# A change to a kernel

A Trainium2 kernel in raw Bass. Each change is traced through the code before it is run; then its result is given, and at the end why.

## The inputs

From the reference program:

~~~python
D_MODEL = 2048
BATCH = 1
SEQ = 512
DEPTH = 1
DEC_BATCH = 8
DEC_SEQ = 4
PAST_LEN = 4096
PAGE_SIZE = 128
N_META = 16
H_A = 4
DH_A = 128
D_A = H_A * DH_A
H_IDX = 16
D_IDX = 64
TOPK_MAX = 256
N_BUCKETS = 32
MAX_DIST = 128
Q_BLOCK = 128
H_B = 12
P_B = 64
D_B = H_B * P_B
N_B = 128
G_B = 2
CONV_W = 4
CONV_B = D_B + 2 * G_B * N_B
H_C = 6
DK_C = 128
DV_C = 128
D_C = H_C * DV_C
CONV_C = 2 * H_C * DK_C + H_C * DV_C
D_MIX = D_A + D_B + D_C
D_FF = 4 * D_MODEL
CHUNK = 64
EPS = 1e-6
ATTN_SCALE = DH_A ** -0.5
IDX_SCALE = (H_IDX * D_IDX) ** -0.5
SPLIT_SIZES = (D_A, D_A, D_A, H_IDX * D_IDX, D_IDX, H_IDX, D_B, CONV_B, H_B, CONV_C, D_C, H_C, H_C)
N_IN = sum(SPLIT_SIZES)
kernel_name = "hybrid_dsa_ssd_gdn_decode_step"
~~~

The reference program's inputs, by name, type and shape:

~~~text
x_prompt: float32 [1, 512, 2048]
x_sample: float32 [8, 4, 2048]
cache_k: float32 [1, 320, 128, 4, 128]
cache_v: float32 [1, 320, 128, 4, 128]
cache_kidx: float32 [1, 320, 128, 64]
page_table: int32 [8, 32]
state_ssm_conv: float32 [1, 8, 3, 1280]
state_ssm: float32 [1, 8, 12, 64, 128]
state_gdn_conv: float32 [1, 8, 3, 2304]
state_gdn: float32 [1, 8, 6, 128, 128]
meta_tokens: float32 [16, 2048]
rel_bias: float32 [32, 4]
norm_mix: float32 [1, 2048]
w_in: float32 [1, 2048, 7784]
q_norm: float32 [1, 128]
k_norm: float32 [1, 128]
ssm_conv_w: float32 [1, 4, 1280]
ssm_conv_b: float32 [1, 1280]
ssm_dt_bias: float32 [1, 12]
ssm_A_log: float32 [1, 12]
ssm_D: float32 [1, 12]
ssm_norm: float32 [1, 768]
gdn_conv_w: float32 [1, 4, 2304]
gdn_dt_bias: float32 [1, 6]
gdn_A_log: float32 [1, 6]
gdn_norm: float32 [1, 128]
w_out: float32 [1, 2048, 2048]
norm_mlp: float32 [1, 2048]
w_up: float32 [1, 2048, 8192]
w_down: float32 [1, 8192, 2048]
~~~

## The kernel

This version passes the check below. Parts that the changes do not touch are left out, as marked.

~~~python
from collections import namedtuple
from contextlib import ExitStack
import numpy as np
import concourse.bass as bass
from concourse import mybir
F32 = mybir.dt.float32
U32 = mybir.dt.uint32
I32 = mybir.dt.int32
ALU = mybir.AluOpType
ACT = mybir.ActivationFunctionType
AX = mybir.AxisListType
AP = bass.AP
P = 128
D = 2048
KT = D // P
SEQ, META = 512, 16
TP = SEQ + META
DB, DT = 8, 4
TS = DB * DT
TOK = TP + TS
HALF = TOK // 2
NT = [128, 128, 128, 128, TOK - 512]
TAIL = NT[4]
TAILP = TP - 512
HA, DH = 4, 128
DA = HA * DH
HI, DI = 16, 64
# ... lines 28 to 123 left out
class LoadAndNorm:
    def __init__(self, nc, dram, sb):
        self.nc, self.dram, self.sb = nc, dram, sb
    def enter(self, ctx, stage, ps):
        sem = lambda n: ctx.enter_context(self.nc.semaphore(f"ln_{n}"))
        sbuf = lambda n, s: ctx.enter_context(self.nc.sbuf_tensor(f"ln_{n}", s, F32))
# ... lines 130 to 138 left out
    def x_tok(self, i):
        if i < 3:
            return self.first3[:, i, :]
        flat = (self.stage if i == 3 else self.tile)[:, :, :].rearrange("p a b -> p (a b)")
# ... lines 143 to 180 left out
        h, sb = self.sb["h"], self.sb
# ... lines 182 to 198 left out
    def turn_out(self, dve):
        for i in range(5):
            for g in range(4):
                n = 4 * i + g
                dve.wait_ge(self.turned, n + 1)
                src = self.turn_ps[n % 4][:, :].rearrange("p (k t) -> p k t", k=4)[:, :, 0:NT[i]]
# ... lines 205 to 238 left out
class ConvAhead:
    def __init__(self, nc, dram, sb, first_load):
        self.nc, self.dram, self.sb, self.at = nc, dram, sb, first_load + DIRECT[0]
    def enter(self, ctx, stored, staged):
        sem = lambda n: ctx.enter_context(self.nc.semaphore(f"ca_{n}"))
        sbuf = lambda n, s: ctx.enter_context(self.nc.sbuf_tensor(f"ca_{n}", s, F32))
# ... lines 245 to 320 left out
    def finish(self, act, job):
# ... lines 322 to 328 left out
        src = AP(tensor=own.tensor, offset=own.offset, ap=[list(own.ap[0]), [7, DB], [1, DT]])
# ... lines 330 to 340 left out
        self.raw_in, self.hi_ready, self.split = (
            [ctx.enter_context(nc.semaphore(f"{tag}_{n}{q}")) for q in range(PARTS)] for n in ("raw_in", "hi_ready", "split"))
# ... lines 343 to 346 left out
def fetch_half(sp, dram, sb, ld, q, done):
    at, half = 0, ld.kn // PARTS
    for col, width in ld.segs:
        k0 = ld.k0 + half * q
        src = dram["w_in"][0, P * k0:P * (k0 + half), col:col + width]
# ... lines 352 to 354 left out
def project_in(nc, dram, sb, plan, tag, banks, side=None, front=None, ahead=None, weights=None, fetched=0, after=None):
    h, ring, raw = sb["h"], sb["w_ring"], sb["w_raw"]
    loads = loads_of(plan)
    N = len(loads)
    with ExitStack() as ctx:
        sem = lambda n: ctx.enter_context(nc.semaphore(f"{tag}_{n}"))
        stage = after.stage if after else ctx.enter_context(nc.sbuf_tensor(f"{tag}_stage", [P, 4, CH], F32))
        ps = [ctx.enter_context(nc.psum_tensor(f"{tag}_ps{n}", [P, CH], F32)) for n in range(banks)]
        weights = weights or Weights(ctx, nc, tag)
        raw_in, hi_ready, split = weights.raw_in, weights.hi_ready, weights.split
# ... lines 365 to 407 left out
        def low(eng, n):
            slot_free(eng, n)
            for q in range(PARTS):
                eng.wait_ge(raw_in[q], arrived(n))
                eng.wait_ge(hi_ready[q], n + 1)
                eng.tensor_tensor(f32r(ring[:, n % 2, 1, half_of(q, n)]), raw[:, q, whole(q, n)],
                                  ring[:, n % 2, 0, half_of(q, n)], ALU.subtract).then_inc(split[q], 1)
# ... lines 415 to 497 left out
        def _(act):
            def high(n):
                slot_free(act, n)
                for q in range(PARTS):
                    act.wait_ge(raw_in[q], arrived(n))
                    act.activation(f32r(ring[:, n % 2, 0, half_of(q, n)]), raw[:, q, whole(q, n)], ACT.Copy
                                   ).then_inc(hi_ready[q], 1)
# ... lines 505 to 600 left out
        self.eng, self.sem, self.n = eng, sem, 0
# ... lines 602 to 611 left out
def convolve(nc, dram, consts, sb):
    with ExitStack() as ctx:
        sem = lambda n: ctx.enter_context(nc.semaphore(n))
        sbuf = lambda n, s: ctx.enter_context(nc.sbuf_tensor(n, s, F32))
# ... lines 616 to 624 left out
        small = [ctx.enter_context(nc.psum_tensor(f"conv_small{n}", [P, P], F32)) for n in range(2)]
# ... lines 626 to 635 left out
        before = lambda at: sum(f in nth for f in strips[0:at])
# ... lines 637 to 645 left out
        raw, bias, alog = sbuf("g_raw", [P, 5, 24]), sbuf("g_bias", [P, 18]), sbuf("g_alog", [P, 18])
# ... lines 647 to 652 left out
        ps = ctx.enter_context(nc.psum_tensor("g_ps", [P, 5, 36], F32))
        pe_ps = ctx.enter_context(nc.psum_tensor("g_el", [P, 13, 18], F32))
        g_par_in, cleared, raw_in, g_chain, exp_u, ln_w, exp_b, rate_ready, g_ready, sums, cums, done = (
            sem(f"g_{n}") for n in ("par_in", "cleared", "raw_in", "chain", "exp_u", "ln_w", "exp_b", "rate_ready",
                                    "g_ready", "sums", "cums", "done"))
        za, wr, sq_ready, summed, root, wend_out = (sem(f"g_{n}") for n in ("za", "wr", "sq_ready", "summed", "root", "wend_out"))
# ... lines 659 to 721 left out
        def _(act):
            def silu(f):
# ... lines 724 to 729 left out
                src = AP(tensor=own.tensor, offset=own.offset, ap=[list(own.ap[0]), [7, DB], [1, DT]])
# ... lines 731 to 906 left out
def scans(nc, dram, consts, sb):
    with ExitStack() as ctx:
        sem = lambda n: ctx.enter_context(nc.semaphore(f"sc_{n}"))
        sbuf = lambda n, s: ctx.enter_context(nc.sbuf_tensor(f"sc_{n}", s, F32))
# ... lines 911 to 913 left out
        flat = lambda ps: ps[:, :, :].rearrange("p a b -> p (a b)")
# ... lines 915 to 1307 left out
        part = slice(384 * k, 384 * (k + 1))
# ... lines 1309 to 1314 left out
def scans_tail(nc, dram, sb):
    with ExitStack() as ctx:
        sem = lambda n: ctx.enter_context(nc.semaphore(f"tl_{n}"))
        sbuf = lambda n, s: ctx.enter_context(nc.sbuf_tensor(f"tl_{n}", s, F32))
# ... lines 1319 to 1322 left out
        flat = lambda ps: ps[:, :, :].rearrange("p a b -> p (a b)")
# ... lines 1324 to 1382 left out
        def _(pool):
# ... lines 1384 to 1420 left out
            for z in range(2):
                part = slice(PB * z, PB * (z + 1))
                src = sb["el"][part, 5:13, 0:12].rearrange("p b (q r) -> p q b r", r=2)[:, :, :, z]
# ... lines 1424 to 1711 left out
def gate_and_norm(nc, dram, sb):
    with ExitStack() as ctx:
        sem = lambda n: ctx.enter_context(nc.semaphore(f"gn_{n}"))
        mix, ss, yb, yc = sb["mix"], sb["gate_ss"], sb["y_ssd"], sb["y_gdn"]
        n, z, z_tail, sq = TAIL, sb["z"], sb["tm"][0:TAIL, 0, :], sb["sT"][0:TAIL, :]
        st_smp = sb["tm"][:, 2:4, :].rearrange("p i c -> p (i c)")[:, 0:DB * DBm].rearrange("p (b h e) -> p b h e", b=DB, h=HC)
        ps = [ctx.enter_context(nc.psum_tensor(f"gn_ps{n}", [P, 4, P], F32)) for n in range(8)]
# ... lines 1719 to 1783 left out
        def _(pe):
            for i in range(5):
# ... lines 1786 to 1788 left out
                for g in range(3):
# ... lines 1790 to 1792 left out
                    for x in range(4):
                        f = 4 * g + x
                        src = (yb if f < 6 else yc)[0:m, i, P * (f % 6):P * (f % 6 + 1)]
                        last = pe.transpose(ps[c % 8][:, x, 0:m], src, sb["ident"][0:m, 0:m])
                    last.then_inc(s["turned"], 1)
KB = 12
UNITS = D // P
# ... lines 1800 to 1805 stand in the diff
    due = [next(stream, None) for stream in streams]
    while any(at is not None for at in due):
        who = min((at, n) for n, at in enumerate(due) if at is not None)[1]
# ... lines 1809 to 1815 left out
def highs_at(n):
    return 9.0 if n == 1 else unit_at(n - 1) + 1.0
def logits_at(i, h):
# ... lines 1819 to 1824 stand in the diff
        sbuf = lambda n, s: ctx.enter_context(nc.sbuf_tensor(f"ao_{n}", s, F32))
        psum = lambda n: ctx.enter_context(nc.psum_tensor(f"ao_{n}", [P, CH], F32))
        att, qz = sbuf("att", [P, 9, TOK]), sbuf("qz", [P, 8, 2, TP])
        qT, kT, kiT = att[:, 0:HA, :], att[:, HA:2 * HA, :], att[:, 2 * HA, :]
        v_tok, wi, toe, causal = sbuf("v_tok", [P, 5, DA]), sbuf("wi", [P, 5, HI]), sbuf("toe", [P, HA, 640]), sbuf("causal", [P, P])
        qi4, wq, sel, selw = sbuf("qi4", [P, P]), sbuf("wq", [P, 2]), sbuf("sel", [P, META]), sbuf("selw", [P, 2, META])
# ... lines 1831 to 1838 stand in the diff
        ring, raw = (sb["ao_ring0"], sbuf("ring1", [P, 2, UW])), sb["ao_raw"]
        s_ps, t_ps, o_bank = [psum("s0"), psum("s1")], psum("t"), psum("o")
        o_ps = o_bank[:, :].rearrange("p (h d) -> p h d", h=HA)
        w_ps = [psum(f"w{n}") for n in range(4)]
        names = ("par_in", "wi_in", "wq_in", "ki_in", "chain", "copied", "w_scaled",
                 "qi4_ready", "blank",
                 "relu_out", "acc", "mask_ready", "bm_ready", "lg_ready", "lg_out", "exp_ready", "p_ready", "p_turned",
                 "pT_out", "pv", "o_out", "score", "sums_out",
# ... lines 1847 to 1852 stand in the diff
        f32r = lambda ap: ap.bitcast(F32R)
        rows, keys = [P, P, P, P, TAILP], [P * (i + 1) for i in range(4)] + [TP]
        blocks = lambda i: [(P * b, min(P, keys[i] - P * b)) for b in range(i + 1)]
        relus = lambda i, h: HI * (i - 1) + h
        half_of = lambda q: slice(UW // PARTS * q, UW // PARTS * (q + 1))
        WIDE = TP // 2
        wide = ((0, slice(0, WIDE)), (1, slice(WIDE, TP)))
# ... lines 1860 to 1871 left out
        def freed(eng, use):
# ... lines 1873 to 1875 left out
            if kind == "i":
                eng.wait_ge(s["relu_out"], relus(i, h) + 1)
            elif kind == "w":
                eng.wait_ge(s["relu_out"], relus(4, 0) + 2 * h + 2)
            elif kind == "s":
                eng.wait_ge(s["sums_out"], 1)
            else:
                eng.wait_ge(s["lg_out"], HA * i + h + 1)
# ... lines 1884 to 1886 left out
        def slot_free(eng, n):
            if n >= 2:
                eng.wait_ge(s["product"], 2 * (n - 1))
        block = ctx.enter_context(nc.Block())
        @block.sync
        def _(sp):
            new = dram["projN"]
            flat = lambda name: (dram[name].rearrange("a b t h d -> (a b t) (h d)") if len(dram[name].shape) == 5
# ... lines 1895 to 1897 left out
            def weights():
                for n in range(1, UNITS):
                    yield unit_at(n - 2) + 4 if n > 2 else 5.0 * (n - 1)
                    for q in range(PARTS):
                        sp.wait_ge(split[q], n)
                        sp.dma_start(raw[:, q, :].rearrange("p (k w) -> p k w", k=KB // PARTS),
                                     w_rows[q][:, :, P * n:P * (n + 1)]).then_inc(raw_in[q], 16)
# ... lines 1905 to 1923 left out
            def skewed(cols, done):
                skew = dram["skew"]
                for h in range(HA):
                    src = AP(tensor=skew.tensor, offset=skew[h].offset + 127 + cols.start, ap=[[767, P], [1, cols.stop - cols.start]])
                    sp.dma_start(toe[:, h, cols], src).then_inc(done, 16)
            def value_rows(i, done):
                tok = slice(P * i, P * i + NT[i])
                sp.dma_start(v_tok[0:NT[i], i, :], new[tok, N_V:N_V + DA]).then_inc(done, 16)
# ... lines 1932 to 1938 left out
            def late_inputs():
                queries(1)
                heads_of_att(slice(P, TOK), qk_in[1])
# ... lines 1942 to 1945 left out
            def tail_weights():
                yield 17.0
                for hh in range(8):
                    sp.dma_start(wq[META * hh:META * (hh + 1), :], new[512:TP, N_WI + 2 * hh:N_WI + 2 * hh + 2]
                                 ).then_inc(s["wq_in"], 16)
            def inputs():
                yield 80.0
# ... lines 1953 to 1958 stand in the diff
                        yield unit_at(n - 3) + 5
                        sp.wait_ge(s["added"], 2 * (n - 3))
                        sp.dma_start(x_t[:, n - 4, META:], xin[:, n % 4, :]).then_inc(x_out[n % 4], 16)
                    if n < UNITS:
                        yield (4.0, 4.1, 6.0, 6.1)[n] if n < 4 else unit_at(n - 3) + 8
                        if n >= 4:
                            sp.wait_ge(x_out[n % 4], 16 * (n // 4))
                        if n == 0:
# ... lines 1967 to 1976 stand in the diff
        def _(pe):
            def weights():
                for n in range(UNITS):
                    for k in range(KB):
# ... lines 1981 to 1987 left out
                        for a, b in ((0, 0), (0, 1), (1, 0)):
                            w = f32r(ring[n % 2][:, a, P * k:P * (k + 1)])
                            for half in range(2):
                                first, last = k == 0 and a == b == 0, k == KB - 1 and a == 1
                                if first and n >= 2:
                                    pe.wait_ge(s["added"], 2 * (n - 2) + half + 1)
# ... lines 1994 to 2163 left out
                        dve.tensor_tensor(dst, dst, w_ps[2 * (n % 2) + half][:, 0:HM], ALU.add).then_inc(s["added"], 1)
# ... lines 2165 to 2219 left out
                dve.tensor_copy(outT[:, :, P * i:P * i + rows[i]], o_ps[:, :, 0:rows[i]]).then_inc(s["o_out"], 1)
# ... lines 2221 to 2305 left out
class SampleKeys:
    GR, AHEAD, NG = 8, 4, PAST // 1024
    def __init__(self, nc, ctx, early, dram, consts, sb):
        self.nc, self.dram, self.consts, self.sb = nc, dram, consts, sb
        sem = lambda n: ctx.enter_context(nc.semaphore(f"sk_{n}"))
        sbuf = lambda n, s, t=F32: early.enter_context(nc.sbuf_tensor(f"sk_{n}", s, t, side="right"))
        part = lambda at, n: sb["early"][:, 512 * at:512 * (at + n)]
        self.raw = [part(n, 1) for n in range(self.AHEAD)]
# ... lines 2314 to 2318 left out
        self.stage = early.enter_context(nc.sbuf_tensor("pi_stage", [P, 4, CH], F32, side="right"))
# ... lines 2320 to 2329 left out
        s, sb, dram = self.s, self.sb, self.dram
# ... lines 2331 to 2343 left out
    def queries(self, sp, staged):
        for n in range(4):
            sp.wait_ge(self.stored[n], 16 * ((staged - n + 3) // 4))
        src = self.dram["projT"][0:(HI - 2) * DI, TP:TOK].rearrange("(h d) t -> d h t", d=DI)
# ... lines 2348 to 2355 left out
        s, sb = self.s, self.sb
# ... lines 2357 to 2429 left out
def sample_scores(nc, dram, consts, sb, keys, weights, loads):
    with ExitStack() as ctx:
        sem = lambda n: ctx.enter_context(nc.semaphore(f"ss_{n}"))
        sbuf = lambda n, s, t=F32: ctx.enter_context(nc.sbuf_tensor(f"ss_{n}", s, t))
# ... lines 2434 to 2442 left out
        raw, sign, q = keys.raw, keys.sign, keys.q_parts
# ... lines 2444 to 2458 left out
        def _(pool):
            def low(n, part):
                pool.wait_ge(weights.hi_ready[part], n + 1)
                pool.tensor_tensor(f32r(ring[:, n, 1, half_of_load(part, loads[n])]), w_raw[:, part, whole_of_load(loads[n])],
                                   ring[:, n, 0, half_of_load(part, loads[n])], ALU.subtract).then_inc(weights.split[part], 1)
# ... lines 2464 to 2590 left out
        self.nc, self.dram, self.sb = nc, dram, sb
# ... lines 2592 to 2599 left out
        s, sb, gains, ss, ps = self.s, self.sb, self.gains, self.ss, self.ps
        chosen, step = Chain(dve, self.chosen), Chain(dve, s["chain"])
        sc, best, idx, qkv = sb["ssc"], sb["best"], sb["idx"], sb["s_qkv"]
# ... lines 2603 to 2615 left out
                dve.tensor_reduce(ss, self.sq, AX.X, ALU.add).then_inc(s["summed"], 1)
# ... lines 2617 to 2629 left out
        s, sb, dram = self.s, self.sb, self.dram
# ... lines 2631 to 2706 left out
class AttendSample:
    dve_lows = DVE_LOWS
    def __init__(self, nc, dram, consts, sb):
        self.nc, self.dram, self.consts, self.sb = nc, dram, consts, sb
    def enter(self, ctx):
        nc = self.nc
        sbuf = lambda n, s, t=F32: ctx.enter_context(nc.sbuf_tensor(f"as_{n}", s, t))
# ... lines 2714 to 2733 left out
        small, pos_bank, dead_bank, self.o_ps = psum("small"), psum("pos_bank"), psum("dead_bank"), psum("o_bank")
# ... lines 2735 to 2781 left out
    def sync(self, sp, n):
# ... lines 2783 to 2791 left out
        if 0 <= i < 5:
            flat = lambda name: self.dram[name].rearrange("a b t h d -> (a b t) (h d)")
# ... lines 2794 to 2827 left out
        s, N, sb = self.s, self.N, self.sb
# ... lines 2829 to 2840 left out
        step(dve.tensor_copy(pos[:, 0:TOPS], sb["idx"][first, :]))
# ... lines 2842 to 2916 left out
                dve.tensor_reduce(self.ss[0:NT[i], :], self.sq[0:NT[i], :, :], AX.X, ALU.add).then_inc(s["summed"], 1)
# ... lines 2918 to 2990 left out
    def tensor(self, pe, place):
        s, sb, N, eye = self.s, self.sb, self.N, self.sb["ident"]
# ... lines 2993 to 3026 left out
        if place % 2 == 1 and 0 <= i < 5:
# ... lines 3028 to 3032 left out
            for x in range(2):
                for h in range(HA):
                    pe.transpose(self.turned_ps[x][:, P * h:P * h + n], self.qk[i % 3][0:n, DA * x + DH * h:DA * x + DH * (h + 1)],
# ... lines 3036 to 3048 left out
        if place == AT_OUT:
            pe.wait_ge(s["o_ready"], 1)
# ... lines 3051 to 3058 stand in the diff
GROUPS = UPS // GJ
IPS = D // (4 * P)
# ... lines 3061 to 3068 left out
def raw_slots():
    at = {"11": 2, "12": 0, "21": 1, "22": 3, "sum": 4, "spare": 5}
    out = []
    for _ in range(QUADS):
        out.append(at)
        at = {"11": at["spare"], "12": at["11"], "21": at["sum"], "22": at["21"], "sum": at["12"], "spare": at["22"]}
    return out
def output_and_mlp(nc, dram, sb):
    with ExitStack() as ctx:
# ... lines 3078 to 3099 stand in the diff
        rows = x[:, 4:16, :].rearrange("p k (a t) -> p (k a) t", a=2)
# ... lines 3101 to 3109 stand in the diff
                landed[q, name] = 16 * uses[slots[q][name]]
        def mix_row(a, r):
            return hc[:, r, a, 7, :] if r < 7 else hc[:, 6, a, 6, :]
# ... lines 3113 to 3118 left out
        def slot_free(eng, n):
            if n >= SLOTS:
                if n - SLOTS < OUT_PIECES:
                    eng.wait_ge(tile_done, 2 * (n - SLOTS + 1))
                else:
# ... lines 3124 to 3135 stand in the diff
                eng.wait_ge(s_done, 4 * q + {"S1": 1, "S3": 2, "S2": 3, "S4": 4}[NAMES[idx]])
            else:
                eng.wait_ge(raw_in[slots[q][NAMES[idx]]], landed[q, NAMES[idx]])
# ... lines 3139 to 3153 stand in the diff
                    src = up[kh][:, :, 2 * P * q + P * mh:2 * P * q + P * (mh + 1)]
                else:
# ... lines 3156 to 3162 stand in the diff
                elif q == 1:
                    sp.wait_ge(prepared, 8)
                else:
                    sp.wait_ge(lo, 6)
                load(q, "11")
                sp.wait_ge(lo, piece(q - 1, 2) + 1 if q else 7)
# ... lines 3169 to 3172 left out
                sp.wait_ge(lo, piece(q - 1, 3) + 1 if q else 8)
                load(q, "21")
                if q:
                    sp.wait_ge(lo, piece(q - 1, 4) + 1)
# ... lines 3177 to 3186 left out
            def load_hidden(g, c):
                slot, half = home(g, c)
                if g < 2:
                    sp.wait_ge(product, 7 * (UPS - 1) + MOVES.index(slot) + 1)
                else:
# ... lines 3192 to 3207 stand in the diff
                    sp.dma_start(x_t[:, 4 * part:4 * part + 4, META:], x[:, 4 * part:4 * part + 4, :]).then_inc(x_saved[part], 16)
            for q in range(QUADS):
                loads(q)
                if q == 0:
                    sp.wait_ge(added, 16)
                    sp.dma_start(x_t[:, 12:16, META:], x[:, 12:16, :]).then_inc(x_saved[3], 16)
                if 2 <= q < UPS + 2:
                    store_hidden(q - 2)
                if q == UPS + 1:
                    sp.wait_ge(x_saved[1], 16)
                    sp.dma_start(x[:, 4:8, :], x_t[:, 4:8, META:]).then_inc(x_back[1], 16)
                if q == UPS + 2:
                    for part in (2, 3):
                        sp.wait_ge(x_saved[part], 16)
                        sp.wait_ge(hid_out, 32 * UPS)
                        sp.dma_start(x[:, 4 * part:4 * part + 4, :], x_t[:, 4 * part:4 * part + 4, META:]
# ... lines 3224 to 3229 left out
        def _(pe):
            def add_squares(t):
                pe.wait_ge(sq_ready, t + 1)
# ... lines 3233 to 3235 left out
                last.then_inc(summed, 1)
            def out_tile(t):
                n, m = t // 2, t % 2
                if m == 0:
                    pe.wait_ge(lo, n + 1)
                if t >= 3:
                    pe.wait_ge(added, t - 2)
                for k in range(KA):
                    if t == 0:
                        pe.wait_ge(mix_lo, k + 1)
# ... lines 3246 to 3250 left out
                last.then_inc(tile_done, 1)
            def bank_ready(q, idx):
                up, b = q < UPS, 7 * (q - UPS)
                if idx == 0:
                    if q == 0:
                        pe.wait_ge(added, KT)
# ... lines 3257 to 3288 left out
            def down_product(q, idx):
                n, c = piece(q, idx), MOVES[idx]
                g, ip = divmod(q - UPS, IPS)
                slot, half = home(g, c)
                pe.wait_ge(lo, n + 1)
# ... lines 3294 to 3308 left out
            for q in range(QUADS):
                for idx in range(7):
                    if q < UPS:
                        up_product(q, idx)
                        if q == idx == 0:
                            add_squares(KT - 2)
                            add_squares(KT - 1)
# ... lines 3316 to 3327 left out
        def _(dve):
            def low(n):
                dve.wait_ge(hi, n + 1)
# ... lines 3331 to 3337 stand in the diff
                        dve.wait_ge(lo, piece(q - 1, 5) + 1)
                    else:
                        dve.wait_ge(prepared, 8)
                    arrived("21")
                    arrived("22")
                    dve.tensor_tensor(at["sum"], at["21"], at["22"], ALU.add).then_inc(s_done, 1)
# ... lines 3344 to 3347 left out
                elif which == "S2":
                    dve.wait_ge(s_done, 4 * q + 2)
                    dve.wait_ge(lo, piece(q, 0) + 1)
                    dve.tensor_tensor(at["11"], at["sum"], at["11"], ALU.subtract).then_inc(s_done, 1)
                else:
                    dve.wait_ge(s_done, 4 * q + 3)
                    dve.wait_ge(lo, piece(q, 1) + 1)
                    dve.tensor_tensor(at["12"], at["12"], at["11"], ALU.subtract).then_inc(s_done, 1)
            def add_tile(t):
                dve.wait_ge(x_in[t // 4], 16)
                dve.wait_ge(tile_done, t + 1)
                b = 2 * (t % 3)
                dve.tensor_tensor(tile2(t), tile2(t), ps[:, b:b + 2, 0:HM], ALU.add).then_inc(added, 1)
            def combos(n):
                tp, even, odd = temp(n), tile2(2 * n), tile2(2 * n + 1)
                g0, g1 = sb["g_mlp"][:, 2 * n:2 * n + 1], sb["g_mlp"][:, 2 * n + 1:2 * n + 2]
                dve.wait_ge(added, 2 * n + 2)
                dve.wait_ge(base, n + 1)
# ... lines 3366 to 3368 left out
                dve.scalar_tensor_tensor(out=tp[:, 1, :], in0=even[:, 1, :], scalar=g0, in1=tp[:, 0, :], op0=ALU.mult,
                                         op1=ALU.subtract).then_inc(t_made, 1)
                dve.wait_ge(t_made, 4 * n + 1)
                dve.scalar_tensor_tensor(out=tp[:, 2, :], in0=odd[:, 1, :], scalar=g1, in1=tp[:, 1, :], op0=ALU.mult,
                                         op1=ALU.subtract).then_inc(t_made, 1)
                dve.wait_ge(t_made, 4 * n + 2)
                dve.tensor_tensor(tp[:, 3, :], tp[:, 2, :], tp[:, 0, :], ALU.subtract).then_inc(t_made, 1)
                dve.scalar_tensor_tensor(out=tp[:, 4, :], in0=odd[:, 0, :], scalar=g1, in1=tp[:, 2, :], op0=ALU.mult,
                                         op1=ALU.subtract).then_inc(t_made, 1)
            def plain_lows(n):
                tp, odd = temp(n), tile2(2 * n + 1)
                dve.wait_ge(plain_hi, 2 * n + 1)
                dve.tensor_tensor(f32r(hc[:, 0, 1, n, :]), tp[:, 0, :], hc[:, 0, 0, n, :], ALU.subtract)
                dve.wait_ge(plain_hi, 2 * n + 2)
                dve.scalar_tensor_tensor(out=f32r(hc[:, 1:3, 1, n, :]), in0=odd, scalar=sb["g_mlp"][:, 2 * n + 1:2 * n + 2],
                                         in1=hc[:, 1:3, 0, n, :], op0=ALU.mult, op1=ALU.subtract).then_inc(plain_lo, 1)
# ... lines 3385 to 3393 left out
            def join(q, idx):
                if idx == 1:
# ... lines 3396 to 3401 left out
                    dve.tensor_tensor(hs[:, H11, :], ps[:, 2, 0:HM], p1, ALU.add).then_inc(joined, 1)
# ... lines 3403 to 3405 left out
                elif idx == 5:
                    dve.wait_ge(product, 7 * q + 6)
                    dve.tensor_tensor(hs[:, H12, :], ps[:, 4, 0:HM], u2, ALU.add).then_inc(joined, 1)
# ... lines 3409 to 3427 left out
            def gather(q, idx):
# ... lines 3429 to 3431 left out
                dve.wait_ge(product, 7 * q + idx + 1)
                if q > UPS or idx:
                    dve.wait_ge(gathered, 7 * (q - UPS) + idx)
# ... lines 3435 to 3451 stand in the diff
                add_tile(2 * n + 1)
                if n:
                    plain_lows(n - 1)
# ... lines 3455 to 3458 left out
            for n in range(piece(0, 2), piece(QUADS, 3)):
# ... lines 3460 to 3485 left out
                if q == 0 and idx == 4:
                    dve.wait_ge(rooted, 1)
                    dve.reciprocal(rstd, rstd).then_inc(rstd_ready, 1)
                    dve.wait_ge(rstd_ready, 1)
# ... lines 3490 to 3493 left out
            for n in range(20):
# ... lines 3495 to 3498 left out
                dve.tensor_copy(y_tok(i)[0:KEPT[i], 512 * c:512 * (c + 1)], ps[0:KEPT[i], n % BANKS, :]).then_inc(tm_out, 1)
        @block.scalar
        def _(act):
            def high(n):
                slot_free(act, n)
                source_ready(act, n)
                act.activation(f32r(ring[:, n % SLOTS, 0, :]), source(n), ACT.Copy).then_inc(hi, 1)
            def square(t):
                act.wait_ge(added, t + 1)
                if t >= 2:
                    act.wait_ge(summed, t - 1)
                act.activation(square_tile(t), x[:, t, :], ACT.Square).then_inc(sq_ready, 1)
            def plain_highs(n):
                g0, g1 = sb["g_mlp"][:, 2 * n:2 * n + 1], sb["g_mlp"][:, 2 * n + 1:2 * n + 2]
                act.wait_ge(added, 2 * n + 2)
                if n == 0:
                    act.wait_ge(mix_lo, KA)
                if n >= 2:
                    act.wait_ge(prepared, n - 1)
                act.activation(temp(n)[:, 0, :], x[:, 2 * n, 0:HM], ACT.Copy, scale=g0).then_inc(base, 1)
                act.activation(f32r(hc[:, 0, 0, n, :]), x[:, 2 * n, 0:HM], ACT.Copy, scale=g0).then_inc(plain_hi, 1)
                act.activation(f32r(hc[:, 1:3, 0, n, :]), tile2(2 * n + 1), ACT.Copy, scale=g1).then_inc(plain_hi, 1)
            def combo_highs(n):
                act.wait_ge(t_made, 4 * n + 4)
                end = 6 if n == 6 else 7
                act.activation(f32r(hc[:, 3:end, 0, n, :]), temp(n)[:, 1:end - 2, :], ACT.Copy).then_inc(t_hi, 1)
                if n == 7:
                    act.activation(f32r(hc[:, 6, 0, 6, :]), temp(6)[:, 4, :], ACT.Copy).then_inc(t_hi, 1)
            def copy_out(q, idx):
# ... lines 3528 to 3535 left out
                act.activation(dst, ps[:, bank_of(q, idx), 0:HM], ACT.Copy).then_inc(copied, 1)
# ... lines 3537 to 3539 left out
            def hidden_highs(q):
# ... lines 3541 to 3543 left out
                else:
                    act.wait_ge(x_saved[2], 16)
                    act.wait_ge(x_saved[3], 16)
# ... lines 3547 to 3561 stand in the diff
                if n:
                    combo_highs(n - 1)
                square(2 * n + 1)
                plain_highs(n)
            combo_highs(OUT_PIECES - 1)
            for n in range(piece(0, 2), piece(QUADS, 3)):
                q, idx = divmod(n - OUT_PIECES, 7)
                done_q, done = divmod(n - OUT_PIECES - 3, 7)
                if n == piece(0, 3):
                    act.wait_ge(summed, KT)
                    act.activation(rstd.rearrange("p (a t) -> p a t", a=2), ps[:, 6:8, 0:HM], ACT.Sqrt,
                                   bias=sb["eps"][:, 0:1], scale=1.0 / D).then_inc(rooted, 1)
                if 0 <= done_q < UPS and done in (0, 2, 3, 4, 6):
                    copy_out(done_q, done)
                if q < QUADS:
                    high(n)
# ... lines 3578 to 3581 left out
            for i in range(5):
                act.wait_ge(tm_out, 4 * i + 4)
                yp, ys, stage = dram["y_prompt"][0], dram["y_sample"].rearrange("b t d -> (b t) d"), y_tok(i)
# ... lines 3585 to 3590 left out
def build(nc, dram, consts):
    with ExitStack() as ctx:
        dram["attT"] = nc.dram_tensor("attT", (P, 9 * TOK), F32).ap()
        dram["convT"] = nc.dram_tensor("convT_scratch", (P, len(AHEAD), TOK), F32).ap()
        dram["hid"] = nc.dram_tensor("hid_scratch", (P, UPS * 14 * HM), F32).ap()
        sbuf = lambda n, s, t=F32: ctx.enter_context(nc.sbuf_tensor(n, s, t))
        sb = {}
        for name, cols in (("ident", P), ("ones", P), ("eps", 1)):
            sb[name] = sbuf(name, [P, cols])
# ... lines 3600 to 3606 stand in the diff
            @block.sync
            def _(sp):
                sp.dma_start(sb["ident"][:, :], consts["c_ident"]).then_inc(const_in, 16)
# ... lines 3610 to 3615 left out
        with ExitStack() as projection:
            own = lambda n, s, t=F32: projection.enter_context(nc.sbuf_tensor(n, s, t))
            sb["h"], sb["w_ring"] = own("h", [P, 2, KT, TOK]), own("w_ring", [P, 2, 2, CHUNK_W])
# ... lines 3619 to 3621 left out
            own = lambda n, s, t=F32: projection.enter_context(nc.sbuf_tensor(f"sm_{n}", s, t))
            for name, shape in (("c_rows", [P, R_OWN + NROW]), ("c_toks", [2 * TS, T_NEWPOS + DT])):
                sb[name] = own(name, shape)
            early = projection.enter_context(ExitStack())
            sb["early"] = early.enter_context(nc.sbuf_tensor("early", [P, 3 * D], F32, side="right"))
# ... lines 3627 to 3640 left out
        with ExitStack() as mixers:
            own = lambda n, s: mixers.enter_context(nc.sbuf_tensor(n, s, F32))
            for name, shape in (("g", [P, 5, 18]), ("dt", [P, 5, 12]), ("beta", [P, 5, 6]), ("cum", [P, 5, 36]),
# ... lines 3644 to 3646 left out
                sb[name] = own(name, shape)
            with ExitStack() as inputs:
                own = lambda n, s: inputs.enter_context(nc.sbuf_tensor(n, s, F32))
                for name, shape in (("tm", [P, 5, TM_COLS]), ("bcT", [P, 4, TOK]), ("sT", [P, DBm]), ("st", [P, HC, P]),
                                    ("kq_tail", [P, HC, 2, TAIL]), ("atT_tail", [P, HC, TAIL]), ("ttT_tail", [P, HC, TAIL])):
                    sb[name] = own(name, shape)
                convolve(nc, dram, consts, sb)
                scans(nc, dram, consts, sb)
                for name, shape in (("s_nat", [P, DB, 6, NB]), ("z", [P, 2, 2 * DBm]), ("norm_b", [P, DBm]), ("norm_c", [P, DK]),
                                    ("gate_ss", [P, 5, 8])):
                    sb[name] = own(name, shape)
                clear_semaphores(nc, sb)
# ... lines 3659 to 3669 stand in the diff
        output_and_mlp(nc, dram, sb)
_INS = ["x_prompt", "x_sample", "cache_k", "cache_v", "cache_kidx", "page_table", "state_ssm_conv", "state_ssm",
        "state_gdn_conv", "state_gdn", "meta_tokens", "rel_bias", "norm_mix", "w_in", "q_norm", "k_norm",
        "ssm_conv_w", "ssm_conv_b", "ssm_dt_bias", "ssm_A_log", "ssm_D", "ssm_norm", "gdn_conv_w", "gdn_dt_bias",
        "gdn_A_log", "gdn_norm", "w_out", "norm_mlp", "w_up", "w_down"]
_LAID_OUT = ("norm_mix", "norm_mlp", "ssm_conv_w", "ssm_conv_b", "gdn_conv_w", "state_ssm_conv", "state_gdn_conv")
_OUTS = [
    ("y_prompt", (1, SEQ, D)), ("y_sample", (DB, DT, D)),
    ("k_prompt", (1, 1, TP, HA, DH)), ("v_prompt", (1, 1, TP, HA, DH)), ("kidx_prompt", (1, 1, TP, DI)),
# ... lines 3679 to 3684 left out
def kernel(**inputs):
# ... lines 3686 to 3690 left out
    arrays, dram, consts = {}, {}, {}
    def given(name, a):
        arrays[name] = a
        return nc.dram_tensor(name, a.shape, _mybir.dt.from_np(a.dtype), kind="ExternalInput").ap()
# ... lines 3695 to 3711 left out
    for name, shape in _OUTS:
        dram[name] = nc.dram_tensor(f"out_{name}", shape, F32, kind="ExternalOutput").ap()
    dram["projT"] = nc.dram_tensor("projT", (R_CONV + NCONV * P, TOK), F32).ap()
    dram["projN"] = nc.dram_tensor("projN", (TOK, NTM), F32).ap()
    dram["skew"] = nc.dram_tensor("skew", (HA, P * 768), F32).ap()
    dram["q_rows"] = nc.dram_tensor("q_rows", (TS, DA), F32).ap()
    dram["xT"] = nc.dram_tensor("xT_scratch", (P, KT * TOK), F32).ap()
    dram["mixT"] = nc.dram_tensor("mixT_scratch", (P, KT * TOK), F32).ap()
# ... lines 3720 to 3722 left out
~~~

## The check

Each version is built for the chip and then run in the instruction-level simulator with its race detector on. The run must end, and the outputs must be finite and agree with the reference within bounds. A version can fail by a data race, a semaphore race, a deadlock, NaN or inf, wrong values, a read of memory that it has not written, or a refusal by the build. The simulator fills memory that was never written with NaN and refuses most reads of bytes that still belong to an earlier tile.

## Change 1, to the kernel above

~~~diff
--- before.py
+++ after.py
@@ -1800,6 +1800,9 @@
 TM = TOK - META
 UW = KB * P
 HM = (TOK - META) // 2
+KA = DA // P
+PIECE = 1024
+MIX_AT = 4 * TP + 4 * TM
 def kept_half(h):
     return slice(h * HM, (h + 1) * HM)
 def in_time(*streams):
@@ -1819,6 +1822,8 @@
     return when(0, 4 * h + 1.2) if i == 0 else when(i + 1, 4 * h + 1.7) if i < 4 else when(5, 1 + h)
 def weights_at(i, h):
     return logits_at(i, h) + (1.5 if i == 0 else 2.8 if i == 4 else 2 * AS_PER[i + 1])
+def out_piece(dram, n):
+    return dram["w_out"][0, 0:DA, :].rearrange("(k p) n -> p k n", p=P)[:, :, 2 * P * n:2 * P * (n + 1)]
 def attend_and_project(nc, dram, consts, sb):
     with ExitStack() as ctx:
         sem = lambda n: ctx.enter_context(nc.semaphore(f"ao_{n}"))
@@ -1831,8 +1836,8 @@
         mix = sb["mix"]
         reused, relu = mix[:, :, :].rearrange("p k t -> p (k t)"), sbuf("relu", [P, 2, TP])
         bm, lg = (reused[:, 2 * TP * x:2 * TP * (x + 1)].rearrange("p (x t) -> p x t", x=2) for x in range(2))
-        outT = reused[:, 4 * TP:8 * TP].rearrange("p (h t) -> p h t", h=HA)
-        xin = reused[:, 8 * TP:8 * TP + 4 * TM].rearrange("p (x t) -> p x t", x=4)
+        xin = reused[:, 4 * TP:MIX_AT].rearrange("p (x t) -> p x t", x=4)
+        outT = reused[:, MIX_AT:MIX_AT + HA * TOK].rearrange("p (h t) -> p h t", h=HA)
         sc, best = sbuf("sc", [P, 3, TP]), sbuf("best", [P, 2, 8])
         mx, den, pT = sbuf("mx", [P, 2]), sbuf("den", [P, 2]), sbuf("pT", [P, 2, 512])
         mh = sbuf("mh", [P, 2, KB, TM])
@@ -1847,6 +1852,7 @@
                  "h_hi", "h_lo", "product", "added")
         s = {n: sem(n) for n in names}
         qi_in = [sem(f"qi_in{n}") for n in range(3)]
+        out_in, samples_in = sem("out_in"), sem("samples_in")
         x_in, x_out = ([sem(f"{n}{q}") for q in range(4)] for n in ("x_in", "x_out"))
         raw_in, hi_ready, split = sb["ao_raw_in"], sb["ao_hi_ready"], sb["ao_split"]
         qk_in, toe_in, v_in = ([sem(f"{n}{x}") for x in range(2)] for n in ("qk_in", "toe_in", "v_in"))
@@ -1953,6 +1959,10 @@
                 for dst, tok, c, n in (("v_prompt", slice(0, TP), N_V, DA), ("v_sample", slice(TP, TOK), N_V, DA),
                                        ("kidx_prompt", slice(0, TP), N_KI, DI), ("kidx_sample", slice(TP, TOK), N_KI, DI)):
                     sp.dma_start(flat(dst), new[tok, c:c + n]).then_inc(s["copied"], 16)
+                for n in range(2):
+                    sp.dma_start(sb["om_raw"][:, n, :].rearrange("p (k w) -> p k w", k=KA), out_piece(dram, n)).then_inc(out_in, 16)
+                sp.dma_start(outT[:, :, TP:TOK], dram["mixT"].rearrange("p (k t) -> p k t", k=KT)[:, 0:HA, TP:TOK]
+                             ).then_inc(samples_in, 16)
             def x_tiles():
                 for n in range(UNITS + 4):
                     if n >= 4:
@@ -1967,10 +1977,9 @@
                             sp.wait_ge(s["h_lo"], KB)
                         sp.dma_start(xin[:, n % 4, :], x_t[:, n, META:]).then_inc(x_in[n % 4], 16)
             in_time(weights(), inputs(), x_tiles(), tail_weights())
-            sp.wait_ge(s["o_out"], 5)
-            for h in range(HA):
-                sp.dma_start(dram["mixT"][:, TOK * h:TOK * h + TP], outT[:, h, :]).then_inc(sb["mix_saved"], 16)
             sp.wait_ge(s["copied"], 64)
+            sp.wait_ge(out_in, 32)
+            sp.wait_ge(samples_in, 16)
             for n in range(4):
                 sp.wait_ge(x_out[n], 16 * UNITS // 4)
         @block.tensor
@@ -3051,8 +3060,6 @@
             pe.transpose(self.t_ps, self.o[:, :], eye[:, :]).then_inc(s["o_turned"], 1)
 BANKS = 8
 KEPT = [128, 128, 128, 128, TS]
-KA = DA // P
-PIECE = 1024
 OUT_PIECES = D // (2 * P)
 UPS = FF // (2 * P)
 GJ = 4
@@ -3078,22 +3085,25 @@
         sem = lambda n: ctx.enter_context(nc.semaphore(f"om_{n}"))
         sbuf = lambda n, s: ctx.enter_context(nc.sbuf_tensor(f"om_{n}", s, F32))
         x, hc, ring = sbuf("x", [P, KT, TM]), sbuf("hc", [P, 7, 2, 8, HM]), sbuf("ring", [P, SLOTS, 2, PIECE])
-        raw, small = sbuf("raw", [P, 6, PIECE]), sbuf("small", [P, 5 * HM])
+        late, small = sbuf("late", [P, 4, PIECE]), sbuf("small", [P, 5 * HM])
+        raw = lambda slot: sb["om_raw"][:, slot, :] if slot < 2 else late[:, slot - 2, :]
+        mix = nc.alloc_sbuf_tensor_at("om_mix", [P, KA, TOK], F32, offset=sb["mix_at"] + 4 * MIX_AT)
         ps = ctx.enter_context(nc.psum_tensor("om_ps", [P, BANKS, CH], F32))
         raw_in = [sem(f"raw_in{n}") for n in range(6)]
         hid_in = [[sem(f"hid_in{b}_{c}") for c in range(7)] for b in range(2)]
         x_in, x_saved, x_back = ([sem(f"{n}{q}") for q in range(4)] for n in ("x_in", "x_saved", "x_back"))
         y_out = [sem(f"y_out{i}") for i in range(5)]
-        (mix_in, mix_hi, mix_lo, hi, lo, tile_done, added, sq_ready, summed, sums_done, rooted, rstd_ready, base, t_made, plain_hi, plain_lo,
+        (mix_hi, mix_lo, hi, lo, tile_done, added, sq_ready, summed, sums_done, rooted, rstd_ready, base, t_made, plain_hi, plain_lo,
          t_hi, prepared, s_done, product, copied, joined, scaled, squared, h_made, h_hi, h_lo, hid_out, gathered, tm_turned, tm_out) = (
-            sem(n) for n in ("mix_in", "mix_hi", "mix_lo", "hi", "lo", "tile_done", "added", "sq_ready", "summed", "sums_done",
+            sem(n) for n in ("mix_hi", "mix_lo", "hi", "lo", "tile_done", "added", "sq_ready", "summed", "sums_done",
                              "rooted", "rstd_ready", "base", "t_made", "plain_hi", "plain_lo", "t_hi", "prepared", "s_done", "product",
                              "copied", "joined", "scaled", "squared", "h_made", "h_hi", "h_lo", "hid_out", "gathered",
                              "tm_turned", "tm_out"))
         f32r = lambda ap: ap.bitcast(F32R)
-        flat = raw[:, :, :].rearrange("p a b -> p (a b)")
-        mix = flat[:, 3 * PIECE:3 * PIECE + KA * TM].rearrange("p (r t) -> p r t", t=HM)
-        temp = lambda n: flat[:, 3 * PIECE + 5 * HM * (n % 2):3 * PIECE + 5 * HM * (n % 2 + 1)].rearrange("p (r t) -> p r t", t=HM)
+        flat = late[:, :, :].rearrange("p a b -> p (a b)")
+        mix_half = lambda r: mix[:, r // 2, META + HM * (r % 2):META + HM * (r % 2 + 1)]
+        mix_pair = lambda k: mix[:, k, META:TOK].rearrange("p (a t) -> p a t", a=2)
+        temp = lambda n: flat[:, PIECE + 5 * HM * (n % 2):PIECE + 5 * HM * (n % 2 + 1)].rearrange("p (r t) -> p r t", t=HM)
         square_tile = lambda t: small[:, TM * (t % 2):TM * (t % 2 + 1)]
         rstd = small[:, 0:TM]
         p1, u2, p5 = (small[:, TM + HM * n:TM + HM * (n + 1)] for n in range(3))
@@ -3101,9 +3111,10 @@
         hs, hsplit, u3 = rows[:, 0:8, :], rows[:, 8:22, :].rearrange("p (a c) t -> p a c t", a=2), rows[:, 22, :]
         hid = dram["hid"].rearrange("p (g c a j t) -> p g c a j t", g=GROUPS, c=7, a=2, j=GJ)
         tile2 = lambda t: x[:, t, :].rearrange("p (a t) -> p a t", a=2)
-        y_tok = lambda i: flat[:, D * (i % 3):D * (i % 3 + 1)]
+        early = sb["om_raw"][:, :, :].rearrange("p a b -> p (a b)")
+        y_tok = lambda i: early if i % 3 == 0 else flat[:, D * (i % 3 - 1):D * (i % 3)]
         slots = raw_slots()
-        landed, uses = {}, [3, 3, 2, 0, 0, 0]
+        landed, uses = {}, [2, 2, 2, 0, 0, 0]
         for q in range(QUADS):
             for name in ("11", "12", "21", "22"):
                 uses[slots[q][name]] += 1
@@ -3124,12 +3135,13 @@
                     eng.wait_ge(product, n - SLOTS - OUT_PIECES + 1)
         def source(n):
             if n < OUT_PIECES:
-                return raw[:, n % 3, :]
+                return raw(n % 3)
             q, idx = divmod(n - OUT_PIECES, 7)
-            return raw[:, slots[q][("11", "12", "11", "sum", "21", "12", "22")[idx]], :]
+            return raw(slots[q][("11", "12", "11", "sum", "21", "12", "22")[idx]])
         def source_ready(eng, n):
             if n < OUT_PIECES:
-                eng.wait_ge(raw_in[n % 3], 16 * (n // 3 + 1))
+                if n >= 2:
+                    eng.wait_ge(raw_in[n % 3], 16 * (n // 3 + (n % 3 == 2)))
                 return
             q, idx = divmod(n - OUT_PIECES, 7)
             if NAMES[idx][0] == "S":
@@ -3139,15 +3151,13 @@
         block = ctx.enter_context(nc.Block())
         @block.sync
         def _(sp):
-            out = dram["w_out"][0, 0:DA, :].rearrange("(k p) n -> p k n", p=P)
             up = dram["w_up"][0].rearrange("(k two p) n -> two p k n", two=2, p=P)
             down = dram["w_down"][0].rearrange("(j two p) n -> two p j n", two=2, p=P)
             x_t = dram["xT"].rearrange("p (k t) -> p k t", k=KT)
             def load_out(n):
                 if n >= 3:
                     sp.wait_ge(lo, n - 2)
-                sp.dma_start(raw[:, n % 3, :].rearrange("p (k w) -> p k w", k=KA), out[:, :, 2 * P * n:2 * P * (n + 1)]
-                             ).then_inc(raw_in[n % 3], 16)
+                sp.dma_start(raw(n % 3).rearrange("p (k w) -> p k w", k=KA), out_piece(dram, n)).then_inc(raw_in[n % 3], 16)
             def load(q, name):
                 mh, kh = int(name[0]) - 1, int(name[1]) - 1
                 if q < UPS:
@@ -3156,7 +3166,7 @@
                     g, ip = divmod(q - UPS, IPS)
                     src = down[kh][:, GJ * g:GJ * (g + 1), 4 * P * ip + 2 * P * mh:4 * P * ip + 2 * P * (mh + 1)]
                 slot = slots[q][name]
-                sp.dma_start(raw[:, slot, :].rearrange("p (k w) -> p k w", k=src.shape[1]), src).then_inc(raw_in[slot], 16)
+                sp.dma_start(raw(slot).rearrange("p (k w) -> p k w", k=src.shape[1]), src).then_inc(raw_in[slot], 16)
             def loads(q):
                 if q >= 2:
                     sp.wait_ge(lo, piece(q - 2, 6) + 1)
@@ -3192,16 +3202,13 @@
                     sp.wait_ge(product, 7 * (UPS + IPS * (g - 1) - 1) + MOVES.index(c) + 1)
                 sp.wait_ge(hid_out, 32 * GJ * (g + 1))
                 sp.dma_start(hc[:, slot, :, GJ * half:GJ * (half + 1), :], hid[:, g, c, :, :, :]).then_inc(hid_in[g % 2][c], 16)
-            load_out(0)
-            load_out(1)
-            sp.wait_ge(sb["mix_saved"], 16 * HA)
-            mix_t = dram["mixT"].rearrange("p (k t) -> p k t", k=KT)
-            sp.dma_start(flat[:, 3 * PIECE:3 * PIECE + KA * TM].rearrange("p (k t) -> p k t", k=KA), mix_t[:, 0:KA, META:]
-                         ).then_inc(mix_in, 16)
-            for part in range(4):
+            def load_x(part):
                 sp.dma_start(x[:, 4 * part:4 * part + 4, :], x_t[:, 4 * part:4 * part + 4, META:]).then_inc(x_in[part], 16)
+            load_x(0)
             for n in range(2, OUT_PIECES):
                 load_out(n)
+                if n < 5:
+                    load_x(n - 1)
                 if n % 2:
                     part = n // 2 - 1
                     sp.wait_ge(added, 4 * (part + 1))
@@ -3331,7 +3338,7 @@
                 dve.tensor_tensor(f32r(ring[:, n % SLOTS, 1, :]), source(n), ring[:, n % SLOTS, 0, :], ALU.subtract
                                   ).then_inc(lo, 1)
             def sums(q, which):
-                at = {name: raw[:, slot, :] for name, slot in slots[q].items()}
+                at = {name: raw(slot) for name, slot in slots[q].items()}
                 arrived = lambda name: dve.wait_ge(raw_in[slots[q][name]], landed[q, name])
                 if which == "S1":
                     if q:
@@ -3435,17 +3442,16 @@
                 if q - UPS in (1, 2, 3) and idx == 0:
                     dve.wait_ge(x_back[ip], 16)
                 dve.tensor_tensor(dst, dst, ps[:, b:b + 2, 0:HM], ALU.add).then_inc(gathered, 1)
-            dve.wait_ge(mix_in, 16)
+            low(0)
             for k in range(KA):
                 dve.wait_ge(mix_hi, k + 1)
                 if k < 3:
-                    dve.tensor_tensor(f32r(hc[:, 2 * k:2 * k + 2, 1, 7, :]), mix[:, 2 * k:2 * k + 2, :],
+                    dve.tensor_tensor(f32r(hc[:, 2 * k:2 * k + 2, 1, 7, :]), mix_pair(k),
                                       hc[:, 2 * k:2 * k + 2, 0, 7, :], ALU.subtract).then_inc(mix_lo, 1)
                 else:
-                    dve.tensor_tensor(f32r(mix_row(1, 6)), mix[:, 6, :], mix_row(0, 6), ALU.subtract)
-                    dve.tensor_tensor(f32r(mix_row(1, 7)), mix[:, 7, :], mix_row(0, 7), ALU.subtract).then_inc(mix_lo, 1)
-                if k < 2:
-                    low(k)
+                    dve.tensor_tensor(f32r(mix_row(1, 6)), mix_half(6), mix_row(0, 6), ALU.subtract)
+                    dve.tensor_tensor(f32r(mix_row(1, 7)), mix_half(7), mix_row(0, 7), ALU.subtract).then_inc(mix_lo, 1)
+            low(1)
             for n in range(OUT_PIECES):
                 add_tile(2 * n)
                 low(n + 2)
@@ -3547,15 +3553,13 @@
                 act.activation(f32r(hsplit[:, 0, 0, :]), hs[:, 0, :], ACT.Copy).then_inc(h_hi, 1)
                 act.activation(f32r(hsplit[:, 0, 1:7, :]), hs[:, 2:8, :], ACT.Copy).then_inc(h_hi, 1)
             high(0)
-            act.wait_ge(mix_in, 16)
             for k in range(KA):
                 if k < 3:
-                    act.activation(f32r(hc[:, 2 * k:2 * k + 2, 0, 7, :]), mix[:, 2 * k:2 * k + 2, :], ACT.Copy).then_inc(mix_hi, 1)
+                    act.activation(f32r(hc[:, 2 * k:2 * k + 2, 0, 7, :]), mix_pair(k), ACT.Copy).then_inc(mix_hi, 1)
                 else:
-                    act.activation(f32r(mix_row(0, 6)), mix[:, 6, :], ACT.Copy)
-                    act.activation(f32r(mix_row(0, 7)), mix[:, 7, :], ACT.Copy).then_inc(mix_hi, 1)
-                if k == 0:
-                    high(1)
+                    act.activation(f32r(mix_row(0, 6)), mix_half(6), ACT.Copy)
+                    act.activation(f32r(mix_row(0, 7)), mix_half(7), ACT.Copy).then_inc(mix_hi, 1)
+            high(1)
             for n in range(OUT_PIECES):
                 square(2 * n)
                 high(n + 2)
@@ -3600,7 +3604,6 @@
         sb["g_mix"], sb["g_mlp"] = sbuf("g_mix", [P, KT]), sbuf("g_mlp", [P, KT])
         sb["gathered"] = [ctx.enter_context(nc.semaphore(f"gathered{n}")) for n in range(RING + 13)]
         sb["states_saved"] = ctx.enter_context(nc.semaphore("states_saved"))
-        sb["mix_saved"] = ctx.enter_context(nc.semaphore("mix_saved"))
         const_in = sb["const_in"] = ctx.enter_context(nc.semaphore("const_in"))
         sb["n_const"] = 4
         with nc.Block() as block:
@@ -3659,11 +3662,13 @@
                 scans_tail(nc, dram, sb)
                 clear_semaphores(nc, sb)
                 sb["mix"] = handed.enter_context(nc.sbuf_tensor("mix", [P, KB, TOK], F32, side="right"))
+                sb["mix_at"] = nc.sbuf_top
                 sb["ao_raw"] = handed.enter_context(nc.sbuf_tensor("ao_raw", [P, PARTS, UW // PARTS], F32, side="right"))
                 sb["ao_ring0"] = handed.enter_context(nc.sbuf_tensor("ao_ring0", [P, 2, UW], F32, side="right"))
                 for name in ("raw_in", "hi_ready", "split"):
                     sb[f"ao_{name}"] = [handed.enter_context(nc.semaphore(f"ao_{name}{q}")) for q in range(PARTS)]
                 gate_and_norm(nc, dram, sb)
+        sb["om_raw"] = ctx.enter_context(nc.sbuf_tensor("om_raw", [P, 2, PIECE], F32))
         attend_and_project(nc, dram, consts, sb)
         handed.close()
         clear_semaphores(nc, sb)
~~~

### Trace

1. The diff, in order.
 - Constants KA=4 and PIECE=1024 move up; MIX_AT and `out_piece` are new.
 - `attend_and_project`: `xin` moves to `reused[4*TP:MIX_AT]`, and `outT` to MIX_AT with row stride TOK. Semaphores `out_in` and `samples_in` are new.
 - SP gains two weight loads into `sb["om_raw"]` and a load of sample columns into `outT`; the `mixT` stores and their `o_out` wait go.
 - `output_and_mlp`: `raw` splits into `om_raw` (slots 0, 1) and `late` (2 to 5). `mix` becomes a tensor at a fixed offset. `mix_in` goes; `temp`, `y_tok`, `uses` and `source_ready` follow.
 - SP interleaves `load_x`; the ACT and DVE openings are reordered.
 - `build`: `mix_saved` goes; `mix_at` and `om_raw` arrive.

2. Layout inside `mix`. TP=528, TOK=560, TM=544. `mix` holds 12*560=6720 floats per partition. `bm` and `lg` take 0..2112. MIX_AT=2112+2176=4288, so `xin` takes 2112..4288 and `outT` 4288..6528. All are disjoint and inside 6720.

3. Are the new bytes of `outT` free of old `mix` rows when written? `outT` now covers rows 7.66 to 11.66. For the sample DMA, SP has already met `sp.wait_ge(s["h_lo"], KB)` at x tile 0 (time 4.0), long before `inputs()` resumes at 80.0. `in_time` takes the earliest entry first, so all twelve rows are split by then. The DVE copies `dve.tensor_copy(outT[:, :, P * i:P * i + rows[i]], ...)` come after block 0's attention product. Their waits against `h_lo` are among left-out lines; the printed lines show nothing unordered.

4. Who writes each column that is read later? The copies cover 128*4+16=528 columns per head and the DMA covers 528..560. `mix_pair(k)` reads 16..560. The source `mixT[..., TP:TOK]` was already what the old load took from the samples, since the old store wrote only 0:TP. Its writer belongs to an earlier phase. The DMA and DVE columns are disjoint, so they need no order between them.

5. Does losing `o_out >= 5` leave ACT reading unfinished DVE writes? SP still waits for every `x_out`, the stores of x tiles. The last of those stores follows DVE's `added`. ACT's read is in a later `nc.Block`, with `clear_semaphores` between, as other compute results (`mix` itself from `gate_and_norm`) pass between blocks. `out_in` at 32 and `samples_in` at 16 are also awaited by SP before the block ends. 32 is the full sum of two DMAs, which agrees with the Trainium skill's DMA page: only the full count says that all data landed.

6. Space in `attend_and_project`, in floats. att 5040, qz 8448, v_tok 2560, wi 80, toe 2560, causal and qi4 256, wq/sel/selw 50, relu 1056, sc 1584, small ones 20, pT 1024, mh 13056, ring1 3072: 38806. Handed: 6720+1536+3072=11328. Constants 289, om_raw 2048. Total 52471 floats = 209884 bytes, plus small padding. The skill's SBUF page gives about 208 KiB usable, 212992 bytes. About 3 KB is left, so it fits on the printed allocations.

7. Space in `output_and_mlp`. `late` plus `om_raw` is 6 pieces, the same as the old `raw`. The sum with three ring slots would be about 1184+8192+34816+121856+24576+16384+5440=212448 bytes; SLOTS is not printed, but the total has not grown.

8. Does the fixed-offset `om_mix` then share bytes with live tensors? If `mix` ends at 212992, it starts at 186112 and `om_mix` spans 203264..212224. With three slots `late` spans about 190624..207008 and `small` the next 5440. So `om_mix` overlaps `late` from about float 3160, and most of `small`. Which writes come early?
 - `load_out(2)` writes `late` floats 0..1024, below the overlap.
 - `temp` spans 1024..3744 of `late`. Its first writer `plain_highs(0)` waits `mix_lo` at KA; later ones follow on ACT, or, in DVE's `combos`, wait for ACT's `base`.
 - `square(0)` writes `small` after `added >= 1`. PE's tile 0 waits `mix_lo` at k+1 up to 4, so all mix reads are over by then.
 - `x`, `hc` and `ring` lie below 203264.
 With two slots only the end of `small` overlaps. The overlap is ordered.

9. Does the address name the right bytes? `sb["mix_at"] = nc.sbuf_top` is read right after the right-side allocation of `mix`, before `ao_raw`. The tensor adds 4*4288 bytes, and its [P,4,560] shape has `outT`'s stride. `handed.close()` frees but writes nothing. `om_raw` goes on the left only after the mixers close, and outlives `attend_and_project`. What `sbuf_top` returns is not printed; its use fits the lower edge of the right stack.

10. Counts in `source_ready`. n=2: 16; n=3, 4: 16; n=5: 16*(1+1)=32; n=6, 7: 32. Slot 0 receives 3 and 6, slot 1 4 and 7, slot 2 2 and 5, matching `uses` [2,2,2]. Pieces 0 and 1 need no wait, by step 5.

11. Could the new SP order hang? `load_x(0)`, `load_out(2)`, `load_x(1)`, `load_out(3)` after lo 1, `load_x(2)`, then `added >= 4`. That needs tiles 0 to 3 with `low(2)` and `low(3)`, both loaded. Next `load_out(4)`, `load_x(3)`, `load_out(5)`, then `added >= 8`: `low(4)`, `low(5)` and x part 1 are issued. `added >= 12` needs `low(7)`, loaded at n=7. No cycle.

12. ACT runs high(0), four mix highs, high(1); DVE runs low(0), four mix lows, low(1). PE's tile 0 needs lo 1 and mix_lo, tile 2 needs lo 2. These agree.

13. Shapes. `mix_pair(k)` is [128,2,272] against `hc[:, 2k:2k+2, ...]`; `mix_half(6)` and `(7)` are row 3's halves. `y_tok` gives three disjoint 2048-float areas. All DVE operands start at partition 0.

14. Weighing. No step reached a failure. The riskiest access is ACT's unwaited read of `om_mix` through a freed address, ordered by the block end and protected from `temp` and `square_tile` by `mix_lo`. The remaining doubt is the unseen allocator behaviour and the unseen `h_lo` waits. The forecast is a pass.

Verdict before the run: it passes the check (chance of passing: 77 in 100).

### Result

The version read memory that it had not written, or went out of bounds.

~~~text
RuntimeError: Attempt to read data for sbuf tensor om_mix_17828 (id: 186) accessed memory that's potentially conflicting with
  - mix (line 3664, 
~~~

## Trying a fix

The message, cut after "line 3664,", says that a read through `om_mix_17828` (id 186) touched bytes that belong to `mix`. Change 1 writes the attention output through `outT`, a view of `sb["mix"]` starting at float MIX_AT = 4288: DVE copies fill columns 0..528, the sample DMA 528..560. `output_and_mlp` then names the same address by a new tensor, `nc.alloc_sbuf_tensor_at("om_mix", ...)`, which nothing ever writes. The first `mix_pair` read on ACT therefore finds bytes still owned by `mix`. A repair must read through the tensor that wrote them. Taking the view from `sb["mix"]`, exactly as `outT` is taken, supplies that and needs no address arithmetic; `mix_at` loses its only use. `mix_pair` and `mix_half` both go through this view, so one definition mends every read.

~~~diff
--- before.py
+++ after.py
@@ -3088,5 +3088,5 @@
         late, small = sbuf("late", [P, 4, PIECE]), sbuf("small", [P, 5 * HM])
         raw = lambda slot: sb["om_raw"][:, slot, :] if slot < 2 else late[:, slot - 2, :]
-        mix = nc.alloc_sbuf_tensor_at("om_mix", [P, KA, TOK], F32, offset=sb["mix_at"] + 4 * MIX_AT)
+        mix = sb["mix"][:, :, :].rearrange("p k t -> p (k t)")[:, MIX_AT:MIX_AT + KA * TOK].rearrange("p (k t) -> p k t", k=KA)
         ps = ctx.enter_context(nc.psum_tensor("om_ps", [P, BANKS, CH], F32))
         raw_in = [sem(f"raw_in{n}") for n in range(6)]
@@ -3663,5 +3663,4 @@
                 clear_semaphores(nc, sb)
                 sb["mix"] = handed.enter_context(nc.sbuf_tensor("mix", [P, KB, TOK], F32, side="right"))
-                sb["mix_at"] = nc.sbuf_top
                 sb["ao_raw"] = handed.enter_context(nc.sbuf_tensor("ao_raw", [P, PARTS, UW // PARTS], F32, side="right"))
                 sb["ao_ring0"] = handed.enter_context(nc.sbuf_tensor("ao_ring0", [P, 2, UW], F32, side="right"))
~~~

Reads now go through the tensor that wrote the bytes, so ownership agrees. No count, size or order changes. The handle is used after `handed.close()`, which the build might refuse. `late` and `small` overlap the view, but their early writes lie elsewhere or wait for `mix_lo`, as far as step 8 could place them. A wrong placement there would likely show as a data race. These two doubts leave a pass likelier than not. Chance of passing: 73 in 100.

The patched version passed the check.

The run confirms that a view of `sb["mix"]` is accepted, also after `handed.close()`. It does not show what `nc.sbuf_top` returns. If that is the base of `mix`, the reads hit the same bytes as before and the patch only quiets the check; the patched version was not run on a chip. "nothing ever writes" holds for the printed lines. "A repair must read through the tensor that wrote them" is too strict: writing the bytes under the new name before the first read would also meet the rule. That `late` and `small` overlap the view is not shown by the printed lines; it rests on values that step 8 assumed. Nothing of the change is given up, and dropping `mix_at` was not tested alone.

## Why change 1 failed

The deciding rule is the one stated under "The check": most reads of bytes that still belong to an earlier tile are refused. The refusal holds here even if the address and the order are right. Before the change the rule was met, because the SP load from `mixT` wrote the bytes into `raw` and `mix` was a view of that same `raw`, read after `mix_in`. The freed state alone was not what the checker refused.

The trace in hindsight. Step 9 left out the deciding question. It asked "Does the address name the right bytes?" and closed on "its use fits the lower edge of the right stack". It checked the address and stride but not who writes those bytes under the new name before the first read. Steps 3 and 4 had already listed the writers; set beside the `alloc_sbuf_tensor_at` line and the stated refusal, they give the failure. Step 14 even picked ACT's read as the riskiest access, yet weighed order and overwriting and left the rest as "unseen allocator behaviour", without asking which tensor the bytes belong to, so its forecast of a pass was false.

Step 8's test of overlap with `late` and `small` answers a later danger, overwriting, and rests on assumed values for SLOTS and the top. Step 5 leaned on a block boundary and an unprinted body of `clear_semaphores`; the patched version's pass supports the order in the simulator only.

To carry over. When a change places a new tensor at a fixed address over another tensor's bytes, check that the bytes are written under the new name before the first read, or read them through a view of the tensor that wrote them; in this simulator, equal addresses and correct order do not make the read acceptable.
